# Second-layer FFN input projections: high and low activation halves side by side in one 512-column matmul, with the two sums added on VectorE

A Trainium2 kernel in raw Bass, reviewed for correctness before it was run.

## The reference

~~~python
import math
import jax, jax.numpy as jnp
from jax import lax
import numpy as np
D_MODEL = 1024
BATCH = 1
SEQ = 256
DEPTH = 2
CHUNK = 64
HEAD_DIM = 64
N_Q_HEADS = 8
N_KV_HEADS = 2
ATTN_WIDTH = N_Q_HEADS * HEAD_DIM
KV_WIDTH = N_KV_HEADS * HEAD_DIM
WINDOW = 128
WINDOW_CHUNKS = WINDOW // CHUNK
ROPE_DIM = HEAD_DIM // 4
ROPE_THETA = 500000.0
CONV_WIDTH = D_MODEL // 2
CONV_KERNEL = 31
SSM_WIDTH = D_MODEL // 2
SSM_GROUP = 16
SSM_GROUPS = SSM_WIDTH // SSM_GROUP
SSM_STATE = 64
N_BRANCH = 3
D_FF = -(-8 * D_MODEL // (3 * 256)) * 256
EPS = 1e-6
DT_MIN = 1e-3
DT_MAX = 1e-1
NEG_INF = -1e30
OFF_K = ATTN_WIDTH
OFF_V = OFF_K + KV_WIDTH
OFF_CA = OFF_V + KV_WIDTH
OFF_CB = OFF_CA + CONV_WIDTH
OFF_SU = OFF_CB + CONV_WIDTH
OFF_G = OFF_SU + SSM_WIDTH
IN_WIDTH = OFF_G + N_BRANCH * D_MODEL
kernel_name = "hybrid_swa_conformer_s5_adaln_trunk"
def rmsnorm(x, g):
    xf = x.astype(jnp.float32)
    y = xf * lax.rsqrt(jnp.mean(xf * xf, axis=-1, keepdims=True) + EPS)
    return (y * g.astype(jnp.float32)).astype(x.dtype)
def layernorm(x, g, b):
    xf = x.astype(jnp.float32)
    mu = jnp.mean(xf, axis=-1, keepdims=True)
    xc = xf - mu
    var = jnp.mean(xc * xc, axis=-1, keepdims=True)
    y = xc * lax.rsqrt(var + EPS) * g.astype(jnp.float32) + b.astype(jnp.float32)
    return y.astype(x.dtype)
def rope_tables(positions):
    inv = ROPE_THETA ** (-jnp.arange(0, ROPE_DIM, 2, dtype=jnp.float32) / ROPE_DIM)
    ang = positions.astype(jnp.float32)[..., None] * inv
    return jnp.cos(ang), jnp.sin(ang)
def apply_partial_rope(t, cos, sin):
    half = ROPE_DIM // 2
    tf = t.astype(jnp.float32)
    t1 = tf[..., :half]
    t2 = tf[..., half:ROPE_DIM]
    cc = cos[:, :, None, :]
    ss = sin[:, :, None, :]
    out = jnp.concatenate([t1 * cc - t2 * ss, t2 * cc + t1 * ss, tf[..., ROPE_DIM:]], axis=-1)
    return out.astype(t.dtype)
def sliding_window_attention(q, k, v, sinks):
    bsz, s = q.shape[0], q.shape[1]
    nc = s // CHUNK
    rep = N_Q_HEADS // N_KV_HEADS
    qc = q.astype(jnp.float32).reshape(bsz, nc, CHUNK, N_KV_HEADS, rep, HEAD_DIM)
    pad = (WINDOW_CHUNKS - 1) * CHUNK
    def band(t):
        tp = jnp.pad(t.astype(jnp.float32), ((0, 0), (pad, 0), (0, 0), (0, 0)))
        tcb = tp.reshape(bsz, nc + WINDOW_CHUNKS - 1, CHUNK, N_KV_HEADS, HEAD_DIM)
        return jnp.concatenate([tcb[:, j:j + nc] for j in range(WINDOW_CHUNKS)], axis=2)
    kb = band(k)
    vb = band(v)
    scores = jnp.einsum('bcqgrd,bckgd->bgrcqk', qc, kb) * (HEAD_DIM ** -0.5)
    slot_chunk = jnp.arange(WINDOW)[None, :] // CHUNK
    valid = (jnp.arange(nc)[:, None] + slot_chunk - (WINDOW_CHUNKS - 1)) >= 0
    scores = jnp.where(valid[None, None, None, :, None, :], scores, NEG_INF)
    sink = sinks.astype(jnp.float32).reshape(N_KV_HEADS, rep)[None, :, :, None, None, None]
    sink = jnp.broadcast_to(sink, scores.shape[:-1] + (1,))
    probs = jax.nn.softmax(jnp.concatenate([scores, sink], axis=-1), axis=-1)[..., :WINDOW]
    out = jnp.einsum('bgrcqk,bckgd->bcqgrd', probs, vb)
    return out.reshape(bsz, s, ATTN_WIDTH).astype(q.dtype)
def conformer_conv(a, b, w_dw, b_dw, ln_g, ln_b, w_pw):
    u = a * jax.nn.sigmoid(b)
    y = lax.conv_general_dilated(
        u, w_dw[:, None, :].astype(u.dtype), window_strides=(1,),
        padding=[(CONV_KERNEL - 1, 0)],
        dimension_numbers=('NWC', 'WIO', 'NWC'),
        feature_group_count=CONV_WIDTH) + b_dw
    y = jax.nn.silu(layernorm(y, ln_g, ln_b))
    return y @ w_pw
def s5_ssm(u, a_re, a_im, log_dt, b_re, b_im, c_re, c_im, d_skip, w_glu_a, w_glu_b):
    bsz, s = u.shape[0], u.shape[1]
    uf = u.astype(jnp.float32).reshape(bsz, s, SSM_GROUPS, SSM_GROUP)
    dt = jnp.exp(log_dt.astype(jnp.float32))[:, None]
    ar = a_re.astype(jnp.float32)
    ai = a_im.astype(jnp.float32)
    mag = jnp.exp(dt * ar)
    abar_re = mag * jnp.cos(dt * ai)
    abar_im = mag * jnp.sin(dt * ai)
    num_re = abar_re - 1.0
    num_im = abar_im
    den = ar * ar + ai * ai
    f_re = (num_re * ar + num_im * ai) / den
    f_im = (num_im * ar - num_re * ai) / den
    br = b_re.astype(jnp.float32)
    bi = b_im.astype(jnp.float32)
    bb_re = f_re[..., None] * br - f_im[..., None] * bi
    bb_im = f_re[..., None] * bi + f_im[..., None] * br
    bu_re = jnp.einsum('bsgi,gpi->bsgp', uf, bb_re)
    bu_im = jnp.einsum('bsgi,gpi->bsgp', uf, bb_im)
    at_re = jnp.broadcast_to(abar_re[None, None], (1, s, SSM_GROUPS, SSM_STATE))
    at_im = jnp.broadcast_to(abar_im[None, None], (1, s, SSM_GROUPS, SSM_STATE))
    def combine(left, right):
        alr, ali, blr, bli = left
        arr, ari, brr, bri = right
        return (arr * alr - ari * ali,
                arr * ali + ari * alr,
                arr * blr - ari * bli + brr,
                arr * bli + ari * blr + bri)
    _, _, h_re, h_im = lax.associative_scan(combine, (at_re, at_im, bu_re, bu_im), axis=1)
    y = (jnp.einsum('bsgp,gop->bsgo', h_re, c_re.astype(jnp.float32))
         - jnp.einsum('bsgp,gop->bsgo', h_im, c_im.astype(jnp.float32)))
    y = y.reshape(bsz, s, SSM_WIDTH) + d_skip.astype(jnp.float32) * u.astype(jnp.float32)
    y = y.astype(u.dtype)
    return (y @ w_glu_a) * jax.nn.sigmoid(y @ w_glu_b)
def setup_inputs(seed: int = 0) -> dict:
    key = jax.random.key(seed)
    ks = jax.random.split(key, 32)
    def nrm(k, shape, scale):
        return jax.random.normal(k, shape, jnp.float32) * scale
    L, D = DEPTH, D_MODEL
    x = nrm(ks[0], (BATCH, SEQ, D), 1.0)
    c = nrm(ks[1], (BATCH, D), 1.0)
    offsets = jax.random.randint(ks[2], (BATCH, 1), 0, 8192, dtype=jnp.int32)
    positions = offsets + jnp.arange(SEQ, dtype=jnp.int32)[None, :]
    n_idx = jnp.arange(SSM_STATE, dtype=jnp.float32)
    log_dt = jax.random.uniform(ks[3], (L, SSM_GROUPS), jnp.float32, math.log(DT_MIN), math.log(DT_MAX))
    return {
        "x": x,
        "c": c,
        "positions": positions,
        "w_mod": nrm(ks[4], (L, D, 6 * D), 0.5 * D ** -0.5),
        "b_mod": nrm(ks[5], (L, 6 * D), 0.02),
        "norm1_g": 1.0 + nrm(ks[6], (L, D), 0.02),
        "w_in": nrm(ks[7], (L, D, IN_WIDTH), D ** -0.5),
        "attn_sinks": nrm(ks[8], (L, N_Q_HEADS), 1.0),
        "w_attn_o": nrm(ks[9], (L, ATTN_WIDTH, D), ATTN_WIDTH ** -0.5),
        "conv_dw_w": nrm(ks[10], (L, CONV_KERNEL, CONV_WIDTH), CONV_KERNEL ** -0.5),
        "conv_dw_b": nrm(ks[11], (L, CONV_WIDTH), 0.02),
        "conv_ln_g": 1.0 + nrm(ks[12], (L, CONV_WIDTH), 0.02),
        "conv_ln_b": nrm(ks[13], (L, CONV_WIDTH), 0.02),
        "conv_pw_w": nrm(ks[14], (L, CONV_WIDTH, D), CONV_WIDTH ** -0.5),
        "ssm_a_re": -0.5 + nrm(ks[15], (L, SSM_GROUPS, SSM_STATE), 0.01),
        "ssm_a_im": jnp.pi * n_idx[None, None, :] + nrm(ks[16], (L, SSM_GROUPS, SSM_STATE), 0.01),
        "ssm_log_dt": log_dt,
        "ssm_b_re": nrm(ks[17], (L, SSM_GROUPS, SSM_STATE, SSM_GROUP), (2 * SSM_GROUP) ** -0.5),
        "ssm_b_im": nrm(ks[18], (L, SSM_GROUPS, SSM_STATE, SSM_GROUP), (2 * SSM_GROUP) ** -0.5),
        "ssm_c_re": nrm(ks[19], (L, SSM_GROUPS, SSM_GROUP, SSM_STATE), (2 * SSM_STATE) ** -0.5),
        "ssm_c_im": nrm(ks[20], (L, SSM_GROUPS, SSM_GROUP, SSM_STATE), (2 * SSM_STATE) ** -0.5),
        "ssm_d": nrm(ks[21], (L, SSM_WIDTH), 0.5),
        "ssm_glu_a": nrm(ks[22], (L, SSM_WIDTH, D), SSM_WIDTH ** -0.5),
        "ssm_glu_b": nrm(ks[23], (L, SSM_WIDTH, D), SSM_WIDTH ** -0.5),
        "w_out": nrm(ks[24], (L, D, D), D ** -0.5),
        "norm2_g": 1.0 + nrm(ks[25], (L, D), 0.02),
        "w_ffn_in": nrm(ks[26], (L, D, 2 * D_FF), D ** -0.5),
        "w_ffn_out": nrm(ks[27], (L, D_FF, D), D_FF ** -0.5),
        "final_norm_g": 1.0 + nrm(ks[28], (D,), 0.02),
    }
def reference(x, c, positions, w_mod, b_mod, norm1_g, w_in, attn_sinks, w_attn_o,
              conv_dw_w, conv_dw_b, conv_ln_g, conv_ln_b, conv_pw_w,
              ssm_a_re, ssm_a_im, ssm_log_dt, ssm_b_re, ssm_b_im, ssm_c_re, ssm_c_im, ssm_d,
              ssm_glu_a, ssm_glu_b, w_out, norm2_g, w_ffn_in, w_ffn_out, final_norm_g):
    bsz, s, _ = x.shape
    cos, sin = rope_tables(positions)
    c_act = jax.nn.silu(c)
    for l in range(DEPTH):
        mod = (c_act @ w_mod[l] + b_mod[l])[:, None, :]
        sh1, sc1, g1, sh2, sc2, g2 = jnp.split(mod, 6, axis=-1)
        h = rmsnorm(x, norm1_g[l]) * (1.0 + sc1) + sh1
        proj = h @ w_in[l]
        q, k, v, ca, cb, su, gates = jnp.split(
            proj, [OFF_K, OFF_V, OFF_CA, OFF_CB, OFF_SU, OFF_G], axis=-1)
        q = apply_partial_rope(q.reshape(bsz, s, N_Q_HEADS, HEAD_DIM), cos, sin)
        k = apply_partial_rope(k.reshape(bsz, s, N_KV_HEADS, HEAD_DIM), cos, sin)
        v = v.reshape(bsz, s, N_KV_HEADS, HEAD_DIM)
        y_attn = sliding_window_attention(q, k, v, attn_sinks[l]) @ w_attn_o[l]
        y_conv = conformer_conv(ca, cb, conv_dw_w[l], conv_dw_b[l], conv_ln_g[l], conv_ln_b[l], conv_pw_w[l])
        y_ssm = s5_ssm(su, ssm_a_re[l], ssm_a_im[l], ssm_log_dt[l], ssm_b_re[l], ssm_b_im[l],
                       ssm_c_re[l], ssm_c_im[l], ssm_d[l], ssm_glu_a[l], ssm_glu_b[l])
        gate_a, gate_c, gate_s = jnp.split(jax.nn.sigmoid(gates), N_BRANCH, axis=-1)
        mixed = gate_a * y_attn + gate_c * y_conv + gate_s * y_ssm
        x = x + g1 * (mixed @ w_out[l])
        h2 = rmsnorm(x, norm2_g[l]) * (1.0 + sc2) + sh2
        gu = h2 @ w_ffn_in[l]
        f_gate, f_up = jnp.split(gu, 2, axis=-1)
        x = x + g2 * ((jax.nn.silu(f_gate) * f_up) @ w_ffn_out[l])
    return rmsnorm(x, final_norm_g)
_drawn_inputs = setup_inputs
def setup_inputs(seed=0):
    import zlib
    import numpy as np
    out = dict(_drawn_inputs(seed))
    spreads = {}
    factors = {'norm1_g': 8.0,
     'attn_sinks': 8.0,
     'conv_dw_b': 8.0,
     'conv_ln_g': 8.0,
     'conv_ln_b': 8.0,
     'ssm_a_re': 64.0,
     'ssm_a_im': 48.72,
     'ssm_log_dt': 56.576,
     'ssm_b_re': 64.0,
     'ssm_b_im': 64.0,
     'ssm_c_re': 64.0,
     'ssm_c_im': 64.0,
     'ssm_glu_b': 3.305,
     'norm2_g': 6.314,
     'final_norm_g': 7.471}
    for name, (base, spread) in spreads.items():
        noise = np.random.default_rng([zlib.crc32(name.encode()), seed]).standard_normal(out[name].shape)
        drawn = base * np.exp(spread * noise) if base else spread * noise
        out[name] = __import__('jax').numpy.asarray(drawn.astype(out[name].dtype))
    for name, factor in factors.items():
        out[name] = (out[name] * factor).astype(out[name].dtype)
    return out
~~~

## The kernel before

This version passed the check below.

Parts that the change does not touch are left out, as marked.

~~~python
from contextlib import ExitStack
import numpy as np
import concourse.bass as bass
from concourse import mybir
ALU = mybir.AluOpType
ACT = mybir.ActivationFunctionType
F32 = mybir.dt.float32
F32R = mybir.dt.float32r
I32 = mybir.dt.int32
AX_X = mybir.AxisListType.X
P = 128
D = 1024
T = 256
DEPTH = 2
DK = D // P
HEAD = 64
NQ = 8
NKV = 2
CHUNK = 64
KEYS = 128
TAPS = 31
PAD = TAPS - 1
CW = 512
CT = CW // P
ST = 16
GROUP = 16
STEPS = 4
NC = T // STEPS
DFF = 2816
FK = DFF // P
EPS = 1e-6
NEG = -1e30
ROPE_DIM = 16
THETA = 500000.0
OFF_K, OFF_V, OFF_CA, OFF_CB, OFF_SU, OFF_G = 512, 640, 768, 1280, 1792, 2304
BC = 256
MODC = 2048
ROUND = 12582912.0
TWO_PI = 6.283185307179586
PI_LOW = float(np.nextafter(np.float32(np.pi), np.float32(0)))
# ... lines 41 to 56 left out
NAMES = block_names()
NB = len(NAMES)
AT = {name: i for i, name in enumerate(NAMES)}
PAIRED, SINGLE = ("gs", "ga", "gc", "wo"), ("gla", "glb", "ao", "cp")
TILES = T // P
# ... lines 62 to 65 left out
UNITS = UNIT0[NB]
NF = FK // 2
WIDE = range(AT[("glb", 0)], AT[("wo", 0)])
# ... lines 69 to 85 left out
BANK_OF, BEFORE = plan_banks()
H_PER_LAYER, H0 = 2 * DK + 4, {"su": 0, "wo": DK, "fg": DK + 4}
Z_AT = (11, 6)
SSM_AT = [{z + 1: 0, z + 4: 1} for z in Z_AT]
STEP_TERMS = [(a, j) for a in range(2) for j in reversed(range(STEPS))]
SSM_IN_AT = [{8: STEP_TERMS[0:2], 9: STEP_TERMS[2:4], 10: STEP_TERMS[4:8]}, {5: STEP_TERMS[0:4], 6: STEP_TERMS[4:8]}]
SSM_OUT_AT = [{z + 5: 0, z + 9: 1} for z in Z_AT]
SSM_Y_AT = [z + 10 for z in Z_AT]
SSM_HI_AT, SSM_LO_AT = [z + 11 for z in Z_AT], [z + 13 for z in Z_AT]
ROPE_AT, V_TURN_AT = 17, 20
PROBS_LAG = 3
SCORES_AT = {19 + 3 * r: r for r in range(4)}
PROBS_AT = {t + PROBS_LAG: r for t, r in SCORES_AT.items()}
ATTEND_AT = {t + PROBS_LAG + 1: r for t, r in SCORES_AT.items()}
ATT_SPLIT_AT = 2 * AT[("ga", 0)] + 1
TAP_COLUMNS_AT = 10
UC_PAD_AT = 11
CONV_PIECES = [(19, 20, 22, 23, 25, 27, 28, 30, 31, 33, 35, 36, 38, 39, 41, 43), (14, 15, 19, 20, 22, 24, 26, 28, 30, 31, 33, 35, 37, 39, 41, 43)]
CONV_AT = [{t: divmod(n, 8) for n, t in enumerate(ts)} for ts in CONV_PIECES]
CONV_MEAN_AT, CONV_VAR_AT = 46, 48
NORM_MODS = 2
MOD_AT = {0: {5 + 3 * (n // 2) + n % 2: (1, n) for n in range(DK)} | {19 + 3 * (n // 2) + n % 2: (2, n) for n in range(DK)}}
MOD_AT[1] = {i: m for i, m in MOD_AT[0].items() if m[0] == 2}
BEFORE_NORM = (AT[("wo", 3)], NB - 1)
MIX_TURN_AT = {2 * AT[("cp", 1)] + 1: (0, 1), 2 * AT[("wo", 0)]: (2,), 2 * AT[("wo", 0)] + 1: (3,)}
PREP_AT = AT[("fg", 1)]
ACC_AT = {i: (1, ng, NORM_MODS + n) for ng, places in enumerate(((41, 42, 43, 44, 46, 47), (53, 56, 58, 59, 61, 62)))
          for n, i in enumerate(places)}
SUM_AT = {49: (1, 0), 64: (1, 1)}
ROUNDS = 2 * STEPS + 2
B_AT = [{}, {PREP_AT + 2: (0,), PREP_AT + 4: (1,)}]
ROUND_AT = [{2: (0, 1), 5: (2, 3), 6: (4, 5), 7: (6, 7), 8: (8, 9)}, {2 * (PREP_AT + 5 + n) + 1: (n,) for n in range(ROUNDS)}]
TABLE_AT = [None, 2 * (PREP_AT + 10)]
POWERS_AT = [[7, 9], [2 * (PREP_AT + 15), 2 * (PREP_AT + 17)]]
B_SPREAD_AT = [{0: 0, 2: 1}, {PREP_AT + 3: 0, PREP_AT + 5: 1}]
C_SPREAD_AT = [{3: 0, 4: 1}, {PREP_AT + 15: 0, PREP_AT + 17: 1}]
TAPS_AT = [11, 2 * (PREP_AT + 19)]
DECAY_AT = [12, 2 * (PREP_AT + 20)]
N_LOADS = {"q": 4, "ao": 2}
N_RAW, N_HI, N_LO = 4, 3, 2
AHEAD = 2
# ... lines 127 to 160 left out
ITEMS, SLOT, LANDED, AFTER = plan_loads()
ACC_NO = {("mod", *m): n for n, m in enumerate(ACC_AT.values())}
PE_MODS = [x for x in ITEMS if x[0] == "mod" and x not in ACC_NO]
SUM_NO = [3 * DK + NORM_MODS + n for n in range(2)]
def mod_no(item):
    return PE_MODS.index(item) + sum(PE_MODS.index(item) >= 3 * DK + NORM_MODS for _ in SUM_NO)
MOD_ENDS = [DK, 2 * DK, 3 * DK, SUM_NO[0] + 1, SUM_NO[1] + 1 + NORM_MODS, SUM_NO[1] + 1 + NORM_MODS + DK]
LO_NO = {}
# ... lines 169 to 171 left out
N_ROWS = 9
PIECES = [[(0, 0, 512), (0, 512, 1024), (1, 0, 512), (1, 512, 1024)],
          [(0, 0, 512), (1, 0, 512), (0, 512, 1024), (1, 512, 768), (1, 768, 1024)]]
ROOT_OF = [{1: 0, 3: 1}, {2: 0, 4: 1}]
def before_norm(n, even, odd):
    return even * ((n + 1) // 2) + odd * (n // 2)
class Steps:
    def __init__(self, sem):
        self.sem, self.n = sem, 0
    def __call__(self, ins):
        self.n += 1
        ins.then_inc(self.sem, 1)
        return self.n
def trunk(nc, A, out):
    with ExitStack() as ctx:
        def sb(name, shape, dt=F32):
            return ctx.enter_context(nc.sbuf_tensor(name, shape, dt))
        def sem(name):
            return ctx.enter_context(nc.semaphore(name))
        bank = [ctx.enter_context(nc.psum_tensor(f"bank{n}", [P, 512], F32)) for n in range(8)]
        b_mod, b_y = bank[2], bank[3]
        b_z = bank[4:8]
        b_out = bank[4:6]
        b_s, b_t = bank[6], bank[7]
        raw = [sb(f"raw{n}", [P, 2048]) for n in range(N_RAW)]
        whi = [sb(f"whi{n}", [P, 2048], F32R) for n in range(N_HI)]
        wlo = [sb(f"wlo{n}", [P, 2048], F32R) for n in range(N_LO)]
        x = sb("x", [P, TILES, D])
        h = sb("h", [P, DK, T])
        hhi = sb("hhi", [P, DK, T], F32R)
        hlo = sb("hlo", [P, DK, T], F32R)
        gate = sb("gate", [P, DK, T])
        gates = gate[:, :, :].rearrange("p a b -> p (a b)").rearrange("p (t n) -> p t n", t=TILES)
        bhi = sb("bhi", [P, 4, T], F32R)
        blo = sb("blo", [P, 4, T], F32R)
        blx = sb("blx", [P, 2 * STEPS * CT * P])
        ca = sb("ca", [P, 2, STEPS, ST, 2 * GROUP])
        kf = sb("kf", [P, CT, STEPS, P])
        ctab = sb("ctab", [P, 4, CT, NC])
        stab = sb("stab", [P, 4, CT, NC])
        decay = sb("decay", [P, 4, CT, NC])
        prod = sb("prod", [P, 4, T])
        m = gate[:, 4:8, :]
        u_ssm = sb("u_ssm", [P, CT, T])
        ys = u_ssm
# ... lines 217 to 297 left out
        mixed, mixt_ready, wo_read, fo_read, s_final_g = (
            sem(n) for n in "mixed mixt_ready wo_read fo_read final_g_landed".split())
        u_ready, z_ready, z_used, s_ready, y_ready, y_used, ys_hi, ys_lo = (
            sem(n) for n in "u_ready z_ready z_used s_ready y_ready y_used ys_hi ys_lo".split())
        qk_ready, rot_ready, rope_ready, vt_ready, v_ready = (
            sem(n) for n in "qk_ready rot_ready rope_ready vt_ready v_ready".split())
        sc_ready, mx_ready, ex_ready, den_ready, pr_ready, pt_ready, pt_copied, pv_ready, at_copied, at_hi, at_lo = (
            sem(n) for n in "sc_ready mx_ready ex_ready den_ready pr_ready pt_ready pt_copied pv_ready at_copied at_hi at_lo".split())
        sigb_ready, uc_ready, first_tap, conv_ready, csum_ready, mean_ready, cent_ready, csq_ready, cvar_ready, cstd_ready, cnorm_ready, csilu_ready, c_hi, c_lo = (
            sem(n) for n in "sigb_ready uc_ready first_tap conv_ready csum_ready mean_ready cent_ready csq_ready cvar_ready cstd_ready cnorm_ready csilu_ready c_hi c_lo".split())
        gate_ready, ao_read, cp_read, glsig_ready, gl_read, gl_mixed = (
            sem(n) for n in "gate_ready ao_read cp_read glsig_ready gl_read gl_mixed".split())
        x_mid, x_next, silu_ready, act_ready, act_hi, act_lo, ffn_sum = (
            sem(n) for n in "x_mid x_next silu_ready act_ready act_hi act_lo ffn_sum".split())
        prep_exp, prep_ang, prep_sin, bc_src, bc_tr, bc_cp, ca_ready, kt_ready, kf_zero, kf_ready = (
            sem(n) for n in "prep_exp prep_ang prep_sin bc_src bc_tr bc_cp ca_ready kt_ready kf_zero kf_ready".split())
        pos_copied, rope_ang, rope_sin, tab_ang, tab_sin, tab_ready = (
            sem(n) for n in "pos_copied rope_ang rope_sin tab_ang tab_sin tab_ready".split())
        wo_half, fin_pool, fin_ready, scaled_pool, fin_act, fin_dve = (
            sem(n) for n in "wo_half fin_pool fin_ready scaled_pool fin_act fin_dve".split())
        w_in, w_ffn_in = A["w_in"], A["w_ffn_in"]
        def by_k(w, l):
            return w[l].rearrange("(k p) n -> p k n", p=P)
        def landed_in(item):
            return raw[SLOT[item]][:, :], s_land[SLOT[item]], LANDED[item]
        def turned_x(n, k):
            b = (1, 3, 4, 5) if n and n % 2 == 0 else (4, 5, 6, 7)
            return bank[b[k // 2]][:, (k % 2) * T:(k % 2 + 1) * T]
        def rinv_bank(n):
            return bank[1 if n == 0 else 3 if n % 2 else 6]
        def round_bank(l, n):
            return b_y if l else (b_y, b_mod)[n % 2]
        gate_row = nc.dram_tensor("gate_row", (2 * DEPTH, D), F32, kind="Internal").ap()
        def x_final(n, p):
            return (x_mid, 5 * (n // 2) + p + 1) if n % 2 else (x_next, 4 * (n // 2 - 1) + p + 1)
        block = ctx.enter_context(nc.Block())
        def spread_gate(eng, l, ng):
            eng.wait_ge(s_ready, 2 * l + 2)
            eng.wait_ge(ys_lo, l + 1)
            eng.wait_ge(g_row, 16 * (2 * l + ng))
            eng.dma_start(g1 if ng == 1 else g2, gate_row[2 * l + ng - 1].rearrange("(o n) -> o n", o=1).to_broadcast([P, D])).then_inc(g_ready, 16)
        def store_gate(eng, l, ng):
            eng.wait_ge(mod_row, 3 * l + ng + 1)
            r = 64 * (ng - 1)
            eng.dma_start(gate_row[2 * l + ng - 1].rearrange("(q n) -> q n", q=2), modrow[r:r + 64:32, :]).then_inc(g_row, 16)
# ... lines 343 to 361 left out
        def load_bias(eng, l, ng):
            eng.dma_start(modrow[0:P:32, :],
                          A["b_mod"][l, ng * MODC:(ng + 1) * MODC].rearrange("(q n) -> q n", q=4)).then_inc(s_bias, 16)
        def late_constants(eng):
            eng.dma_start(rot[:, :], A["c_rot"]).then_inc(s_const2, 16)
# ... lines 367 to 448 left out
        def _(pe):
# ... lines 450 to 473 left out
            def mod_block(l, ng, k):
# ... lines 475 to 479 left out
                elif k == 0 and (l, ng) != (1, 1):
                    pe.wait_ge(mod_ready, 3 * l + ng)
                    if (l, ng) == (0, 1):
                        pe.wait_ge(bc_cp, ROUNDS)
# ... lines 484 to 487 left out
            def mod_sum(l, ng):
                pe.wait_ge(s_modacc, (DK - NORM_MODS) * (ng + 1))
                if ng:
                    pe.wait_ge(mod_ready, 3 * l + ng)
                for q in range(4):
                    last = mm(b_mod[32 * q:32 * q + 32, :], ones[:, 0:32], modacc[:, q * 512:(q + 1) * 512],
# ... lines 494 to 513 left out
            def spread_rinv(n, t):
# ... lines 515 to 517 left out
                mm(rinv_bank(n)[:, t * P:(t + 1) * P], ones[:, :], rinv[:, t * P:(t + 1) * P], start=True, stop=True,
                   skip_group_check=True).then_inc(rinv_spread, 1)
            def mix_turn(l, g):
                pe.wait_ge(mixed, 4 * l + g + 1)
# ... lines 522 to 625 left out
            def prep_round(l, n):
# ... lines 627 to 637 left out
                elif n:
                    pe.wait_ge(mod_ready, 1)
                else:
                    pe.wait_ge(vec_cp, 1)
# ... lines 642 to 665 left out
            def main_block(l, i, middle):
                kind, n = NAMES[i]
                mi = l * NB + i
                W, V = whi[mi % N_HI], wlo[mi % N_LO]
# ... lines 670 to 675 left out
                if n == 0 and kind in ("su", "fg"):
# ... lines 677 to 689 left out
                    for k in range(DK):
                        pe.wait_ge(hlo_ready, h0 + k + 1)
                        for c in range(2):
                            last = mm(o[:, c * T:(c + 1) * T], w8[0][:, k, c * P:(c + 1) * P], hlo[:, k, :], start=False, stop=(k == DK - 1),
                                      skip_group_check=True)
                    last.then_inc(s_unit, 1)
                elif kind in SINGLE:
                    if n == 0 and kind != "gla":
                        pe.wait_ge({"ao": at_lo, "cp": c_lo, "glb": ys_lo}[kind], l + 1)
                    for t in range(TILES):
                        o = unit_bank(l, i, t)
                        tok = slice(t * P, (t + 1) * P)
                        for k in range(4):
                            last = hi_lo(o[:, :], bhi[:, k, tok], blo[:, k, tok], w4[0][:, k, :], w4[1][:, k, :], k == 0, k == 3)
                        last.then_inc(s_unit, 1)
                        if t == 0:
                            middle()
                elif kind in PAIRED:
                    part = n % 2
                    for t in range(TILES):
# ... lines 710 to 722 left out
                        if part:
                            last.then_inc(s_unit, 1)
                        if t == 0:
                            middle()
                    if not part:
                        last.then_inc(s_unit, 1)
                elif kind == "fo":
                    w2 = [w[:, :].rearrange("p (k n) -> p k n", k=2) for w in (W, V)]
                    pe.wait_ge(act_lo, l * NF + n + 1)
                    for t in range(TILES):
                        tok = slice(t * P, (t + 1) * P)
                        for half in range(2):
                            cols = slice(half * 512, (half + 1) * 512)
                            for k in range(2):
                                a = (n % 2) * 2 + k
                                last = hi_lo(bank[4 + 2 * t + half][:, :], bhi[:, a, tok], blo[:, a, tok], w2[0][:, k, cols], w2[1][:, k, cols],
                                             n == 0 and k == 0, n == NF - 1 and k == 1)
                            if n == NF - 1 and (t, half) != (TILES - 1, 1):
                                last.then_inc(ffn_sum, 1)
                        if t == 0:
                            middle()
                    last.then_inc(s_unit, 1)
                else:
                    o = unit_bank(l, i)
                    for c in range(2):
                        for k in range(DK):
                            st = [w[:, k, c * P:(c + 1) * P] for w in w8]
                            last = hi_lo(o[:, c * T:(c + 1) * T], st[0], st[1], hhi[:, k, :], hlo[:, k, :], k == 0, k == DK - 1)
                        if c == 0:
                            middle()
                    last.then_inc(s_unit, 1)
            def small_columns(l):
                pe.wait_ge(s_rows[l], 16 * N_ROWS)
                pe.wait_ge(ldt_spread, l + 1)
                if l:
                    pe.wait_ge(rinv_copied, 2 * l)
                nc.tensor.transpose(b_y[:, 0:VROWS], rows, ident[0:VROWS, 0:VROWS])
                last = nc.tensor.transpose(b_y[:, P:P + ST], ldtr, ident[0:ST, 0:ST])
# ... lines 761 to 803 left out
            pe.wait_ge(s_c, 16)
            nc.tensor.transpose(b_mod[:, 0:DK], crow[:, :], ident[0:DK, 0:DK]).then_inc(c_tr, 1)
            for k in range(DK):
                mod_block(0, 0, k)
# ... lines 808 to 865 left out
        def _(pool):
# ... lines 867 to 877 left out
            for l in range(DEPTH):
                for i in range(NB):
# ... lines 880 to 883 left out
                    if mi >= N_LO:
                        pool.wait_ge(s_unit, used(mi - N_LO))
                    nc.gpsimd.tensor_tensor(wlo[mi % N_LO][:, :], raw[SLOT[("main", l, i)]][:, :], whi[mi % N_HI][:, :].bitcast(F32),
                                            ALU.subtract).then_inc(s_lo["pool"], 1)
# ... lines 888 to 896 left out
        def _(act):
            step = Steps(s_act)
            fn = nc.scalar.activation
            def halves(ap):
                return ap.rearrange("p (c t) -> p c t", c=2)
            def hi(mi):
# ... lines 903 to 906 left out
                if mi >= N_HI:
                    act.wait_ge(s_unit, used(mi - N_HI))
                fn(whi[mi % N_HI][:, :], raw[SLOT[item]][:, :], ACT.Copy).then_inc(s_hi, 1)
            def unit(l, i, n=0):
                act.wait_ge(s_unit, l * UNITS + UNIT0[i] + n + 1)
                return bank[BANK_OF[(l, i, n)]][:, :]
            def square(n, p):
# ... lines 914 to 936 left out
            def norm_hi(n, k0, k1):
                shift = M_SH2 if n % 2 else M_SH1
                for k in range(k0, k1):
                    act.wait_ge(h_full, DK * n + k + 1)
                    fn(hhi[:, k, :], h[:, k, :], ACT.Identity, bias=modv[:, shift + k:shift + k + 1]).then_inc(hhi_ready, 1)
            def rinv_copy(n):
                act.wait_ge(rinv_spread, TILES * (n + 1))
                fn(rinv_rows[:, :], rinv_bank(n)[:, 0:T], ACT.Copy).then_inc(rinv_copied, 1)
            def mix_hi(l, g):
                n, t = divmod(g, TILES)
                act.wait_ge(mixt_ready, 4 * l + g + 1)
                fn(hhi[:, 4 * n:4 * n + 4, t * P:(t + 1) * P], (b_s, b_t)[g % 2][:, :].rearrange("p (k q) -> p k q", k=4), ACT.Copy).then_inc(hhi_ready, 1)
            def prep(l):
                act.wait_ge(vec_cp, l + 1)
# ... lines 951 to 1031 left out
            def att_hi(l):
                act.wait_ge(at_copied, 4 * (l + 1))
                act.wait_ge(s_unit, used(l * NB + AT[("gla", 1)]))
                fn(bhi[:, :, :], att, ACT.Copy).then_inc(at_hi, 1)
            def conv_mean(l):
# ... lines 1037 to 1040 left out
            def conv_silu(l):
# ... lines 1042 to 1047 left out
                act.wait_ge(csilu_ready, l + 1)
                act.wait_ge(s_unit, used(l * NB + AT[("ao", 1)]))
                fn(bhi[:, :, :], yc[:, :, :], ACT.Copy).then_inc(c_hi, 1)
            def ssm_hi(l):
# ... lines 1052 to 1054 left out
            def post(l, i):
# ... lines 1056 to 1060 left out
                elif kind == "q":
                    fn(qT[:, two, :], halves(unit(l, i)), ACT.Copy).then_inc(qk_ready, 1)
                elif kind == "kv":
                    b = unit(l, i)
                    fn(kT[:, :], b[:, 0:T], ACT.Copy)
                    fn(vT[:, :], b[:, T:2 * T], ACT.Copy).then_inc(qk_ready, 1)
                elif kind == "cb":
                    if 2 * l + n:
                        act.wait_ge(uc_ready, 2 * l + n)
                    fn(tmp[:, :, :], halves(unit(l, i)), ACT.Sigmoid).then_inc(sigb_ready, 1)
                elif kind in ("ga", "gc", "gs"):
                    if n % 2 == 0:
                        return
                    u = n // 2
                    for t in range(TILES):
                        act.wait_ge(s_unit, l * UNITS + UNIT0[i] + t + 1)
                        if kind == "gs":
                            act.wait_ge(ca_ready, 2 * (l + 1))
                            act.wait_ge(rope_ready, 3 * (l + 1))
                        else:
                            act.wait_ge(gl_mixed if kind == "ga" else ao_read, 4 * l + 2 * u + t + 1)
                        fn(gates[:, t, u * 512:(u + 1) * 512], bank[BANK_OF[(l, i - 1, t)]][:, :], ACT.Sigmoid).then_inc(gate_ready, 1)
                elif kind == "glb":
                    for t in range(TILES):
                        b = unit(l, i, t)
                        if n:
                            act.wait_ge(gl_read, 4 * l + t + 1)
                        fn(prod[:, 2 * t:2 * t + 2, :], halves(b), ACT.Sigmoid).then_inc(glsig_ready, 1)
                elif kind == "fg":
                    b = unit(l, i)
                    if n >= 2:
                        act.wait_ge(act_lo, l * NF + n - 1)
                    a = 2 * (n % 2)
                    fn(gate[:, a:a + 2, :], halves(b), ACT.Silu).then_inc(silu_ready, 1)
                elif kind == "wo":
                    for p in {1: (0, 1), 3: (2, 3, 4)}.get(n, ()):
                        mean_square(2 * l + 1, p)
                elif kind == "fu":
                    act.wait_ge(act_ready, l * NF + n + 1)
                    if n >= 2:
                        act.wait_ge(s_unit, used(l * NB + AT[("fo", n - 2)]))
                    a = 2 * (n % 2)
                    fn(bhi[:, a:a + 2, :], gate[:, a:a + 2, :], ACT.Copy).then_inc(act_hi, 1)
            def side(l, t):
                if t - 2 in SCORES_AT:
                    softmax_scale(l, SCORES_AT[t - 2])
# ... lines 1107 to 1142 left out
            act.wait_ge(c_tr, 1)
            fn(cact[:, :], b_mod[:, 0:DK], ACT.Silu).then_inc(silu_c, 1)
            act.wait_ge(s_const, 32)
            for p in range(4):
# ... lines 1147 to 1153 left out
            for l in range(DEPTH):
                for i in range(NB):
# ... lines 1156 to 1166 left out
                    if (l, i) == (0, 2):
                        act.wait_ge(rope_ang, 1)
                        fn(sinr[:, :], tmp[:, 0, :], ACT.Sin)
                        fn(cosr[:, :], tmp[:, 0, :], ACT.Sin, scale=0.5).then_inc(rope_sin, 1)
                    post(l, i)
                    if l == 0:
# ... lines 1173 to 1189 left out
        def _(dve):
            step = Steps(s_dve)
            V = nc.vector
# ... lines 1193 to 1196 left out
            def rows4(ap, n):
                return ap.rearrange("p (o t) -> p o t", o=1).to_broadcast([P, n, T])
            def halves(ap):
                return ap.rearrange("p (c t) -> p c t", c=2)
            def flat(ap):
                return ap[:, :, :].rearrange("p a b -> p (a b)")
            def lo(mi, half=None):
# ... lines 1204 to 1206 left out
                if mi >= N_LO:
                    dve.wait_ge(s_unit, used(mi - N_LO))
                n = slice(0, 2048) if half is None else slice(1024 * half, 1024 * half + 1024)
                part = V.tensor_tensor(wlo[mi % N_LO][:, n], raw[SLOT[("main", *divmod(mi, NB))]][:, n], whi[mi % N_HI][:, n].bitcast(F32),
                                       ALU.subtract)
                if half != 0:
                    part.then_inc(s_lo["dve"], 1)
            def unit(l, i, n=0):
                dve.wait_ge(s_unit, l * UNITS + UNIT0[i] + n + 1)
                return bank[BANK_OF[(l, i, n)]][:, :]
            def reduce_angle(dst, src, k):
# ... lines 1218 to 1223 left out
            EARLY = ("ao", "cp", "gla", "wo")
# ... lines 1225 to 1273 left out
            def b_source(l, a):
# ... lines 1275 to 1287 left out
                then(tt(x1, inputs(1 - a), factor(1), ALU.mult))
                tt(x0, x0, x1, (ALU.subtract, ALU.add)[a]).then_inc(b_ready, 1)
            def c_powers(l, a):
                if (l, a) == (1, 0):
# ... lines 1292 to 1305 left out
                then(tt(x1, outputs(1 - a), power(1), ALU.mult))
                tt(x0, x0, x1, (ALU.add, ALU.subtract)[a]).then_inc(cc_ready, 1)
            def by_chunk(ap):
                return ap.rearrange("p (c q) -> p q c", q=4).rearrange("p q (c o) -> p q c o", o=1).to_broadcast([P, 4, CT, NC])
# ... lines 1310 to 1320 left out
            def mod_vectors(l, ng):
                n = 3 * l + ng
                dve.wait_ge(mod_tr, n + 1)
                c0 = 16 * ng
                V.tensor_copy(modv[:, c0:c0 + 16].rearrange("p (q j) -> p j q", q=4), b_mod[:, :].rearrange("p (j r) -> p j r", j=4)[:, :, 0:P:32]).then_inc(mod_ready, 1)
                dve.wait_ge(mod_ready, n + 1)
                if ng != 1:
                    s, m0, r0 = (scale1, M_SC1, R_N1) if ng == 0 else (scale2, M_SC2, R_N2)
# ... lines 1329 to 1331 left out
            def mod_bias(n):
                dve.wait_ge(s_bias, 16 * (n + 1))
                dve.wait_ge(s_modused, MOD_ENDS[n])
                tt(modrow[:, :], b_mod[:, :], modrow[:, :], ALU.add).then_inc(mod_row, 1)
            def mod_accumulate(l, ng, k):
                item = ("mod", l, ng, k)
                weights, landed, value = landed_in(item)
                w = cact[:, k:k + 1]
                if k == NORM_MODS:
                    if ng == 0:
                        dve.wait_ge(hhi_ready, H0["fg"] + DK)
                        dve.wait_ge(bc_src, 2 * l + 2)
                    else:
# ... lines 1345 to 1359 left out
            def norm(l, kind, n, s, shift):
                h0 = H_PER_LAYER * l + H0[kind]
                dve.wait_ge(xt_ready, 4 * n + 4)
                dve.wait_ge(rinv_copied, n + 1)
                for k in range(DK):
                    V.scalar_tensor_tensor(out=h[:, k, :], in0=turned_x(n, k), scalar=s[:, k:k + 1], in1=rinv_rows[:, :],
# ... lines 1366 to 1368 left out
                for k in range(DK):
                    dve.wait_ge(hhi_ready, h0 + k + 1)
                    V.scalar_tensor_tensor(out=hlo[:, k, :], in0=h[:, k, :], scalar=modv[:, shift + k:shift + k + 1],
                                           in1=hhi[:, k, :].bitcast(F32), op0=ALU.add, op1=ALU.subtract).then_inc(hlo_ready, 1)
            def mix_lo(l, g):
                n, t = divmod(g, TILES)
                dve.wait_ge(hhi_ready, H_PER_LAYER * l + H0["wo"] + g + 1)
                tok = slice(t * P, (t + 1) * P)
                tt(hlo[:, 4 * n:4 * n + 4, tok], (b_s, b_t)[g % 2][:, :].rearrange("p (k q) -> p k q", k=4),
                   hhi[:, 4 * n:4 * n + 4, tok].bitcast(F32), ALU.subtract).then_inc(hlo_ready, 1)
            def rope(l, c):
                dve.wait_ge(rot_ready, 3 * l + c + 1)
# ... lines 1381 to 1384 left out
                then(V.tensor_tensor(q, q, rows4(cosr[:, :], w), ALU.mult))
                V.tensor_tensor(q, q, rtmp[:, 0:w, :], ALU.add).then_inc(rope_ready, 1)
                dve.wait_ge(rope_ready, 3 * l + c + 1)
            def softmax_max(l, r):
# ... lines 1389 to 1406 left out
            def ssm(l, half):
# ... lines 1408 to 1436 left out
                step(tt(s[:, 0], c2[:, 0], s2[:, 1], ALU.subtract))
                tt(s[:, 1], s2[:, 0], c2[:, 1], ALU.add).then_inc(s_ready, 1)
            def ssm_y(l):
                dve.wait_ge(y_ready, 2 * (l + 1))
# ... lines 1441 to 1459 left out
                V.tensor_tensor(yc[:, :, :], yc[:, :, :], rows4(mean[:, :], 4), ALU.subtract).then_inc(cent_ready, 1)
            def conv_norm(l):
                dve.wait_ge(cstd_ready, l + 1)
                then(V.reciprocal(mean[:, :], mean[:, :]))
                V.tensor_tensor(yc[:, :, :], yc[:, :, :], rows4(mean[:, :], 4), ALU.mult).then_inc(cnorm_ready, 1)
                dve.wait_ge(c_hi, l + 1)
                V.tensor_tensor(blo[:, :, :], yc[:, :, :], bhi[:, :, :].bitcast(F32), ALU.subtract).then_inc(c_lo, 1)
            def ssm_lo(l):
                dve.wait_ge(ys_hi, l + 1)
                in_time = "p k (n j) -> p k n j"
                tt(blo[:, :, :].rearrange(in_time, j=STEPS), ys[:, :, :].rearrange("p k (j n) -> p k n j", j=STEPS),
                   bhi[:, :, :].bitcast(F32).rearrange(in_time, j=STEPS), ALU.subtract).then_inc(ys_lo, 1)
            def post(l, i, parts=(0, 1)):
                kind, n = NAMES[i]
                if kind == "ca":
                    b = unit(l, i)
                    dve.wait_ge(sigb_ready, 2 * l + n + 1)
                    V.tensor_tensor(uc[:, 2 * n:2 * n + 2, PAD:PAD + T], halves(b), tmp[:, :, :], ALU.mult).then_inc(uc_ready, 1)
                    dve.wait_ge(uc_ready, 2 * l + n + 1)
                elif kind in ("ao", "cp", "gla"):
                    for t in parts:
                        cols = slice(n * 512, (n + 1) * 512)
                        v = 4 * l + 2 * n + t + 1
                        b = unit(l, i, t)
                        if t == 0 and n == 0:
                            dve.wait_ge(gate_ready, 12 * l + {"gla": 4, "ao": 8, "cp": 12}[kind])
                        if kind == "gla":
                            dve.wait_ge(glsig_ready, v)
                            tt(tmp[:, :, :], halves(b), prod[:, 2 * t:2 * t + 2, :], ALU.mult).then_inc(gl_read, 1)
                            dve.wait_ge(gl_read, v)
                            tt(mix[:, t, cols], flat(tmp), gates[:, t, cols], ALU.mult).then_inc(gl_mixed, 1)
                            dve.wait_ge(gl_mixed, v)
                        elif kind == "ao":
                            tt(flat(tmp), b, gates[:, t, cols], ALU.mult).then_inc(ao_read, 1)
                            dve.wait_ge(ao_read, v)
                            then(tt(mix[:, t, cols], mix[:, t, cols], flat(tmp), ALU.add))
                        else:
                            tt(flat(tmp), b, gates[:, t, cols], ALU.mult).then_inc(cp_read, 1)
                            dve.wait_ge(cp_read, v)
                            tt(mix[:, t, cols], mix[:, t, cols], flat(tmp), ALU.add).then_inc(mixed, 1)
                            dve.wait_ge(mixed, v)
                elif kind == "wo":
# ... lines 1502 to 1504 left out
                    for p in [p for p in range(5) if PIECES[1][p][1] // 512 == u and PIECES[1][p][0] in parts]:
# ... lines 1506 to 1509 left out
                        else:
                            dve.wait_ge(s_unit, l * UNITS + UNIT0[i] + t + 1)
                        if p == 0:
                            dve.wait_ge(g_ready, 16 * (2 * l + 1))
                        b = b_y if p == 4 else bank[BANK_OF[(l, i - 1, t)]]
                        tt(flat(tmp)[:, 0:c1 - c0], b[:, 0:c1 - c0], g1[:, c0:c1], ALU.mult).then_inc(wo_read, 1)
                        dve.wait_ge(wo_read, v)
                        tt(x[:, t, c0:c1], x[:, t, c0:c1], flat(tmp)[:, 0:c1 - c0], ALU.add).then_inc(x_mid, 1)
                        dve.wait_ge(x_mid, v)
                        if p == 3:
                            root(2 * l + 1, 0)
                elif kind == "fu":
                    b = unit(l, i)
                    a = slice(2 * (n % 2), 2 * (n % 2) + 2)
                    v = l * NF + n + 1
                    dve.wait_ge(silu_ready, v)
                    V.tensor_tensor(gate[:, a, :], halves(b), gate[:, a, :], ALU.mult).then_inc(act_ready, 1)
                    dve.wait_ge(act_hi, v)
                    V.tensor_tensor(blo[:, a, :], gate[:, a, :], bhi[:, a, :].bitcast(F32), ALU.subtract).then_inc(act_lo, 1)
                elif kind == "fo" and n == NF - 1:
                    dve.wait_ge(g_ready, 16 * (2 * l + 2))
                    for p, (t, c0, c1) in enumerate(PIECES[0]):
                        v = 4 * l + p + 1
                        if p < 3:
                            dve.wait_ge(ffn_sum, 3 * l + p + 1)
                        else:
                            dve.wait_ge(s_unit, used(l * NB + i))
                        tt(flat(tmp), bank[4 + p][:, :], g2[:, c0:c1], ALU.mult).then_inc(fo_read, 1)
                        dve.wait_ge(fo_read, v)
                        tt(x[:, t, c0:c1], x[:, t, c0:c1], flat(tmp), ALU.add).then_inc(x_next, 1)
                        dve.wait_ge(x_next, v)
                        if p == 2:
                            root(2 * l + 2, 0)
# ... lines 1543 to 1553 left out
            def small_vectors_in(l):
# ... lines 1555 to 1557 left out
                V.tensor_copy(vec[l][:, :], b_y[:, 0:VROWS])
                V.tensor_copy(ldv[l][:, :], b_y[:, P:P + ST]).then_inc(vec_cp, 1)
            def taps_in(l):
                dve.wait_ge(tap_tr, l + 1)
                V.tensor_copy(tapv[l][:, :, :], b_y[:, 256:384].rearrange("p (c k) -> p c k", c=CT)[:, :, 0:TAPS]).then_inc(tap_cp, 1)
            def side(l, t):
                if l == 0 and t == TAP_COLUMNS_AT:
# ... lines 1565 to 1620 left out
            for l in range(DEPTH):
                for i in range(NB):
# ... lines 1623 to 1630 left out
                    if (l, i) == (0, 2):
                        dve.wait_ge(s_const2, 16 * 3)
                        then(V.tensor_copy(tmp[:, 1, :], posi))
                        then(V.tensor_scalar(tmp[:, 1, :], tmp[:, 1, :], consts[:, 6:7], None, ALU.mult))
                        reduce_angle(tmp[:, 0, :], tmp[:, 1, :], kT[:, :]).then_inc(rope_ang, 1)
                        dve.wait_ge(rope_sin, 1)
                        then(V.tensor_tensor(cosr[:, :], cosr[:, :], cosr[:, :], ALU.mult))
                        then(V.tensor_scalar(cosr[:, :], cosr[:, :], -2.0, 1.0, ALU.mult, ALU.add))
                    if l + 1 < DEPTH:
                        if i == PREP_AT - 1:
                            small_vectors_in(l + 1)
                            taps_in(l + 1)
                        if i == PREP_AT:
                            discretize(l + 1)
                        if i == PREP_AT + 1:
                            b_factor(l + 1)
                    if l + 1 < DEPTH and NAMES[i] == ("wo", 2):
                        spread_ldt(l + 1)
                    if i < NB - 1 and NAMES[i] != ("wo", 3):
                        lo(l * NB + i + AHEAD, 0 if i == NB - 2 else None)
                    if (l, i) == (0, 0):
                        b_source(0, 1)
                    if l + 1 < DEPTH and i in B_AT[l + 1]:
                        b_source(l + 1, B_AT[l + 1][i][0])
                    post(l, i, (1,) if NAMES[i][0] in EARLY else (0, 1))
                    for m3 in acc_at(l, i):
                        mod_accumulate(*m3)
                    if NAMES[i] == ("wo", 3):
                        lo(l * NB + i + AHEAD, 0)
                        root(2 * l + 1, 1)
                        lo(l * NB + i + AHEAD, 1)
# ... lines 1662 to 1668 left out
_INS = ("x", "c", "positions", "w_mod", "b_mod", "norm1_g", "w_in", "attn_sinks", "w_attn_o", "conv_dw_w", "conv_dw_b",
# ... lines 1670 to 1691 left out
def kernel(**inputs):
# ... lines 1693 to 1696 left out
    A = {n: nc.dram_tensor(f"in_{n}", a.shape, mybir.dt.from_np(a.dtype), kind="ExternalInput").ap() for n, a in arrays.items()}
    out = nc.dram_tensor("out_0", (1, T, D), F32, kind="ExternalOutput").ap()
# ... lines 1699 to 1702 left out
~~~

## The change

The FFN gate and up projections of the last layer build each product from three float32r terms: high by high, low weight by high, and high weight by low activation. Storing `hhi` and `hlo` next to each other in `hb` lets one 512-column matmul take both activation halves against the same high weights. The low-weight term is added to the first 256 columns only. Each 128-column half of a block gets its own PSUM bank, and VectorE adds the two sides into `gate` or `tmp`, starting on the first half while TensorE works on the second.

~~~diff
--- before.py
+++ after.py
@@ -197,10 +197,10 @@
         whi = [sb(f"whi{n}", [P, 2048], F32R) for n in range(N_HI)]
         wlo = [sb(f"wlo{n}", [P, 2048], F32R) for n in range(N_LO)]
         x = sb("x", [P, TILES, D])
         h = sb("h", [P, DK, T])
-        hhi = sb("hhi", [P, DK, T], F32R)
-        hlo = sb("hlo", [P, DK, T], F32R)
+        hb = sb("hb", [P, DK, 2 * T], F32R)
+        hhi, hlo = hb[:, :, 0:T], hb[:, :, T:2 * T]
         gate = sb("gate", [P, DK, T])
         gates = gate[:, :, :].rearrange("p a b -> p (a b)").rearrange("p (t n) -> p t n", t=TILES)
         bhi = sb("bhi", [P, 4, T], F32R)
         blo = sb("blo", [P, 4, T], F32R)
@@ -306,10 +306,10 @@
         sigb_ready, uc_ready, first_tap, conv_ready, csum_ready, mean_ready, cent_ready, csq_ready, cvar_ready, cstd_ready, cnorm_ready, csilu_ready, c_hi, c_lo = (
             sem(n) for n in "sigb_ready uc_ready first_tap conv_ready csum_ready mean_ready cent_ready csq_ready cvar_ready cstd_ready cnorm_ready csilu_ready c_hi c_lo".split())
         gate_ready, ao_read, cp_read, glsig_ready, gl_read, gl_mixed = (
             sem(n) for n in "gate_ready ao_read cp_read glsig_ready gl_read gl_mixed".split())
-        x_mid, x_next, silu_ready, act_ready, act_hi, act_lo, ffn_sum = (
-            sem(n) for n in "x_mid x_next silu_ready act_ready act_hi act_lo ffn_sum".split())
+        x_mid, x_next, silu_ready, act_ready, act_hi, act_lo, ffn_sum, ffn_half, ffn_read = (
+            sem(n) for n in "x_mid x_next silu_ready act_ready act_hi act_lo ffn_sum ffn_half ffn_read".split())
         prep_exp, prep_ang, prep_sin, bc_src, bc_tr, bc_cp, ca_ready, kt_ready, kf_zero, kf_ready = (
             sem(n) for n in "prep_exp prep_ang prep_sin bc_src bc_tr bc_cp ca_ready kt_ready kf_zero kf_ready".split())
         pos_copied, rope_ang, rope_sin, tab_ang, tab_sin, tab_ready = (
             sem(n) for n in "pos_copied rope_ang rope_sin tab_ang tab_sin tab_ready".split())
@@ -326,8 +326,15 @@
         def rinv_bank(n):
             return bank[1 if n == 0 else 3 if n % 2 else 6]
         def round_bank(l, n):
             return b_y if l else (b_y, b_mod)[n % 2]
+        def side_by_side(l, i):
+            return l == DEPTH - 1 and NAMES[i][0] in ("fg", "fu") and NAMES[i] != ("fg", 0)
+        def pair_banks(i):
+            return (bank[0], bank[1]) if NAMES[i][0] == "fg" else (b_mod, b_y)
+        def pair_no(i):
+            kind, n = NAMES[i]
+            return 2 * n - 1 + (kind == "fu")
         gate_row = nc.dram_tensor("gate_row", (2 * DEPTH, D), F32, kind="Internal").ap()
         def x_final(n, p):
             return (x_mid, 5 * (n // 2) + p + 1) if n % 2 else (x_next, 4 * (n // 2 - 1) + p + 1)
         block = ctx.enter_context(nc.Block())
@@ -741,8 +748,26 @@
                                 last.then_inc(ffn_sum, 1)
                         if t == 0:
                             middle()
                     last.then_inc(s_unit, 1)
+                elif side_by_side(l, i):
+                    o, j = pair_banks(i), pair_no(i)
+                    for c in range(2):
+                        if j == 0 and c == 0:
+                            pe.wait_ge(mod_ready, 3 * DEPTH)
+                            pe.wait_ge(rinv_copied, 2 * DEPTH)
+                        elif j == 1 and c == 0:
+                            pe.wait_ge(silu_ready, NF * l + 1)
+                        elif j > 1:
+                            pe.wait_ge(ffn_read, 2 * (j - 2) + c + 1)
+                        for k in range(DK):
+                            mm(o[c][:, :], w8[0][:, k, c * P:(c + 1) * P], hb[:, k, :], start=(k == 0), stop=False, skip_group_check=True)
+                            last = mm(o[c][:, 0:T], w8[1][:, k, c * P:(c + 1) * P], hhi[:, k, :], start=False, stop=(k == DK - 1),
+                                      skip_group_check=True)
+                        if c == 0:
+                            last.then_inc(ffn_half, 1)
+                            middle()
+                    last.then_inc(s_unit, 1)
                 else:
                     o = unit_bank(l, i)
                     for c in range(2):
                         for k in range(DK):
@@ -1086,13 +1111,17 @@
                         if n:
                             act.wait_ge(gl_read, 4 * l + t + 1)
                         fn(prod[:, 2 * t:2 * t + 2, :], halves(b), ACT.Sigmoid).then_inc(glsig_ready, 1)
                 elif kind == "fg":
-                    b = unit(l, i)
-                    if n >= 2:
-                        act.wait_ge(act_lo, l * NF + n - 1)
                     a = 2 * (n % 2)
-                    fn(gate[:, a:a + 2, :], halves(b), ACT.Silu).then_inc(silu_ready, 1)
+                    if side_by_side(l, i):
+                        act.wait_ge(ffn_read, 2 * pair_no(i) + 2)
+                        b = gate[:, a:a + 2, :]
+                    else:
+                        b = halves(unit(l, i))
+                        if n >= 2:
+                            act.wait_ge(act_lo, l * NF + n - 1)
+                    fn(gate[:, a:a + 2, :], b, ACT.Silu).then_inc(silu_ready, 1)
                 elif kind == "wo":
                     for p in {1: (0, 1), 3: (2, 3, 4)}.get(n, ()):
                         mean_square(2 * l + 1, p)
                 elif kind == "fu":
@@ -1468,10 +1497,21 @@
                 dve.wait_ge(ys_hi, l + 1)
                 in_time = "p k (n j) -> p k n j"
                 tt(blo[:, :, :].rearrange(in_time, j=STEPS), ys[:, :, :].rearrange("p k (j n) -> p k n j", j=STEPS),
                    bhi[:, :, :].bitcast(F32).rearrange(in_time, j=STEPS), ALU.subtract).then_inc(ys_lo, 1)
+            def add_sides(l, i, c):
+                kind, n = NAMES[i]
+                if c == 0:
+                    dve.wait_ge(ffn_half, pair_no(i) + 1)
+                else:
+                    dve.wait_ge(s_unit, l * UNITS + UNIT0[i] + 1)
+                b = pair_banks(i)[c]
+                o = tmp[:, c, :] if kind == "fu" else gate[:, 2 * (n % 2) + c, :]
+                V.tensor_reduce(o, b[:, :].rearrange("p (s t) -> p t s", s=2), AX_X, ALU.add).then_inc(ffn_read, 1)
             def post(l, i, parts=(0, 1)):
                 kind, n = NAMES[i]
+                if side_by_side(l, i):
+                    add_sides(l, i, 1)
                 if kind == "ca":
                     b = unit(l, i)
                     dve.wait_ge(sigb_ready, 2 * l + n + 1)
                     V.tensor_tensor(uc[:, 2 * n:2 * n + 2, PAD:PAD + T], halves(b), tmp[:, :, :], ALU.mult).then_inc(uc_ready, 1)
@@ -1518,13 +1558,17 @@
                         dve.wait_ge(x_mid, v)
                         if p == 3:
                             root(2 * l + 1, 0)
                 elif kind == "fu":
-                    b = unit(l, i)
                     a = slice(2 * (n % 2), 2 * (n % 2) + 2)
                     v = l * NF + n + 1
+                    if side_by_side(l, i):
+                        dve.wait_ge(ffn_read, 2 * pair_no(i) + 2)
+                        b = tmp[:, :, :]
+                    else:
+                        b = halves(unit(l, i))
                     dve.wait_ge(silu_ready, v)
-                    V.tensor_tensor(gate[:, a, :], halves(b), gate[:, a, :], ALU.mult).then_inc(act_ready, 1)
+                    V.tensor_tensor(gate[:, a, :], b, gate[:, a, :], ALU.mult).then_inc(act_ready, 1)
                     dve.wait_ge(act_hi, v)
                     V.tensor_tensor(blo[:, a, :], gate[:, a, :], bhi[:, a, :].bitcast(F32), ALU.subtract).then_inc(act_lo, 1)
                 elif kind == "fo" and n == NF - 1:
                     dve.wait_ge(g_ready, 16 * (2 * l + 2))
@@ -1645,8 +1689,10 @@
                         if i == PREP_AT + 1:
                             b_factor(l + 1)
                     if l + 1 < DEPTH and NAMES[i] == ("wo", 2):
                         spread_ldt(l + 1)
+                    if side_by_side(l, i):
+                        add_sides(l, i, 0)
                     if i < NB - 1 and NAMES[i] != ("wo", 3):
                         lo(l * NB + i + AHEAD, 0 if i == NB - 2 else None)
                     if (l, i) == (0, 0):
                         b_source(0, 1)
~~~

## The check

The check is the build for the chip, then a run in the instruction-level simulator with its race detector on. The run must end, and the outputs must be finite and agree with the reference within bounds. The ways it can end:

A. it passes
B. a data race: two accesses to the same memory (SBUF, PSUM or DRAM) that nothing orders, a PSUM bank conflict among them
C. a semaphore race: a wait that different increments can meet, or an increment or clear that is not ordered with a wait and can change what the wait sees
D. deadlock or hang: instructions wait on each other for ever, whether the build finds the cycle, the simulator stops, or the run times out
E. NaN or inf turns up in an output or on the way
F. wrong values: finite, but they differ from the reference by more than the check allows
G. a read of memory that was never written or still holds another tile's data, or an access out of bounds
H. the build refuses the kernel: no space, an operand or instruction that the hardware rules do not allow, or a check of the builder such as low-precision accumulation
I. the chip stops the program with an error

## The review, before the run

**PSUM banks.** `pair_banks` gives `fg` banks 0 and 1 and `fu` banks 2 and 3, while `fo` keeps accumulating in banks 4 to 7. The pairs number fu0=0, fg1=1, fu1=2, up to fu10=20.
- Reuse is two pairs apart. PE waits `ffn_read >= 2*(j-2)+c+1`, and `add_sides` for pair j-2, half c, is exactly that increment. fu1 waits for 1 and then 2; fg2 (j=3) waits for 3 and then 4.
- fu0 has no earlier pair, so it waits `mod_ready` 6, the last `mod_vectors` read of `b_mod`. It also waits `rinv_copied` 4, ScalarE's read of `rinv_bank(3)`, which is bank 3. The `wo` piece in `b_y` is older still: `x_mid` feeds the norm.
- fg1 waits for `silu_ready` of fg0. That suffices if fg0's planned bank is 0 or 1. The plan is out of sight, but banks 2 and 3 carry modulation and prep work in the first layer's FFN.
- VectorE reads one bank of a pair while PE writes the other, so no collision arises.

**Accumulation.** The first matmul with `start=(k == 0)` covers all 512 columns, so it clears and sets every bit. The low-weight matmul with `start=False` then adds to columns 0:T. Columns T:2T never see `stop=True`. The Trainium skill's PSUM page says the last flag has no effect, and `skip_group_check=True` is passed. Each output fits one bank.

**Semaphore counts.** `ffn_half` rises once per pair, on PE alone. `ffn_read` rises twice per pair, on VectorE alone. `s_unit` still rises once per block. The ScalarE wait `2 * pair_no(i) + 2` is the second sum of that pair. Each counter has a single incrementing engine.

**`gate` slot reuse.** VectorE now writes `gate` for fg(n), and ScalarE's old `act_lo` wait is gone on this path. The slot was last read for fu(n-2), by ScalarE into `bhi` and by VectorE into `blo`.
- VectorE has already waited on `act_hi` for the ScalarE read.
- `ffn_half` comes from PE. The placement of side work fits fo(n-2) preceding fg(n), and `fo` waits on `act_lo`.
- VectorE's `ffn_read` wait in fu(n-1) covers its own read in any case, since the sums it waits for were issued after that read. The in-place Silu follows `ffn_read`, and the multiply follows `silu_ready`.

**`tmp`.** fu writes `tmp[:, c, :]`, then waits on `ffn_read` before reading it. The next write to `tmp` comes after `act_hi`, which follows the multiply's `act_ready`. The `wo` and last `fo` uses are on the same engine and fenced by waits.

**Deadlock.** VectorE's order is sum 0, `lo(i+2)`, sum 1.
- `lo(i+2)` needs block i finished on PE. For j > 1, block i needs only sums of pair j-2 and weights prepared earlier; pairs 0 and 1 have the waits on earlier steps named above instead of the sums.
- ScalarE's fg step now depends on a VectorE step behind `lo(i+2)`, so `hi(i+2)` must precede `post(i)` on ScalarE. That loop body is hidden. The old fu step already had the same dependency through `act_ready`, so the order must hold.

**Layout.** `hhi` and `hlo` become views of `hb` with the same total size and dtype. Visible uses slice rows or token ranges and bitcast at equal width, which works on strided views. A hidden use that flattens either buffer would fail the build. Ready counts are safe, because fg0 has already waited for every `hlo` row.

**Reduction.** `"p (s t) -> p t s"` reduces two elements per output from one PSUM source, with fp32 output of 256 columns. All three product terms are kept; only the rounding order changes.

**Least trusted place.** The hidden parts deserve the least trust: other uses of `hhi`/`hlo`, fg0's planned bank, and the argument order of `tensor_reduce`. The visible code is consistent with all three being right.

Chances: A 82%, B 5%, C 1%, D 3%, E 1%, F 2%, G 1%, H 4%, I 1%.

Forecast: A

## The result

The version passed the check. It also gave the right result on a Trainium2 chip.

## An earlier try

An earlier version of this change was refused by the build:

~~~text
AssertionError: tensor_tensor: in0 and in1 cannot both be in PSUM; an instruction reads at most one non-scalar input from PSUM (copy one to SBUF first)
  line 1745, in kernel: trunk(nc, A, out)
  line 1218, in trunk: @block.vector
  line 1694, in _: add_sides(l, i, 0)
  line 1509, in add_sides: tt(o, b[:, 0:T], b[:, T:2 * T], ALU.add).then_inc(ffn_read, 1)
~~~

From that version to this one:

~~~diff
--- before.py
+++ after.py
@@ -1500,19 +1500,19 @@
                    bhi[:, :, :].bitcast(F32).rearrange(in_time, j=STEPS), ALU.subtract).then_inc(ys_lo, 1)
             def add_sides(l, i, c):
                 kind, n = NAMES[i]
                 if c == 0:
                     dve.wait_ge(ffn_half, pair_no(i) + 1)
                 else:
                     dve.wait_ge(s_unit, l * UNITS + UNIT0[i] + 1)
                 b = pair_banks(i)[c]
                 o = tmp[:, c, :] if kind == "fu" else gate[:, 2 * (n % 2) + c, :]
-                tt(o, b[:, 0:T], b[:, T:2 * T], ALU.add).then_inc(ffn_read, 1)
+                V.tensor_reduce(o, b[:, :].rearrange("p (s t) -> p t s", s=2), AX_X, ALU.add).then_inc(ffn_read, 1)
             def post(l, i, parts=(0, 1)):
                 kind, n = NAMES[i]
                 if side_by_side(l, i):
                     add_sides(l, i, 1)
                 if kind == "ca":
                     b = unit(l, i)
                     dve.wait_ge(sigb_ready, 2 * l + n + 1)
                     V.tensor_tensor(uc[:, 2 * n:2 * n + 2, PAD:PAD + T], halves(b), tmp[:, :, :], ALU.mult).then_inc(uc_ready, 1)
                     dve.wait_ge(uc_ready, 2 * l + n + 1)
~~~

## Which parts matter

Each of these was run through the same check:

- the change without its part at lines 1090 to 1094 (from `b = unit(l, i)`) of the kernel before: failed with a data race ("PsumBankConflict: PSUM bank conflict (core 0): Activation READ(bank0) and the earlier DVE READ(bank0) both use PSUM bank 0, partitions 0-31, and nothing orders them: the earlier instruction is DVE instruction #840 and engine Activation is only synchronized with DVE instructions through #838. Two engines may not access one 2048-byte PSUM bank within the same 32-partition quadrant at the same time, reads included and whether or not their bytes overlap (here partitions 0-127 on DVE and 0-127 on Activation): the bank is one single-ported RAM per partition an")

## Why

**ScalarE and the pair banks.** In the last layer VectorE is the only reader of the new pairs. The `fg` step now waits `act.wait_ge(ffn_read, 2 * pair_no(i) + 2)` and takes `b = gate[:, a:a + 2, :]`, so Silu works in SBUF on the finished sums.

The run with this part left out decides its role. ScalarE then read a planned bank, which was bank 0, released only by `s_unit` and, for later blocks, an old `act_lo` count. A VectorE read of bank 0 was unordered with it, and the detector reported a bank conflict. Two reads are enough for one. By the code the values would also have been wrong there: a half of that bank holds one side of a sum, not one 128-column half of the block (not run).

**One PSUM operand.** The earlier try added `b[:, 0:T]` and `b[:, T:2 * T]` with `tensor_tensor`, and the build refused it because both inputs lay in PSUM. The present line gives `V.tensor_reduce` one view, `b[:, :].rearrange("p (s t) -> p t s", s=2)`. It adds the same two elements for each output and reads one operand.

**Bank reuse by TensorE.** Pairs alternate between banks 2, 3 and banks 0, 1, so a bank returns two pairs later.
- `pe.wait_ge(ffn_read, 2 * (j - 2) + c + 1)` names exactly the sum that emptied it. For j=3 the waits are 3 and 4, the two sums of pair 1. A value one lower would no longer name that sum; whether some other wait would still hold TensorE back is not shown (not run).
- Pair 0 waits for `mod_ready` 6 and `rinv_copied` 4, which close the older readers of `b_mod` and `b_y`.
- Pair 1 waits for the Silu of `fg` 0.

**Within a pair.** `ffn_half` follows the last matmul into `o[0]`, and the pair's next matmuls go to `o[1]`. The early sum and the later matmuls therefore use different banks.

**Accumulation.** The first wide matmul has `start=(k == 0)` over all 512 columns. The low-weight matmul then adds to columns 0:T with `start=False`. Had the narrow matmul carried a start flag, it would have cleared the written bits of the whole bank. By the PSUM page of the Trainium skill, the next wide matmul would then overwrite columns T:2T instead of adding (not run).

**`gate` and `tmp`.** Dropping the `act_lo` wait on ScalarE is sound because VectorE is now the first writer of the slot. In `post` for fu(n-2), VectorE waits on `act_hi`, so ScalarE's copy has finished. VectorE's own last read, the `blo` subtraction, is covered by VectorE's `ffn_read` wait in fu(n-1), since the sums it waits for were issued after that read. In these `fu` blocks `tmp` is read after `dve.wait_ge(ffn_read, 2 * pair_no(i) + 2)`, and is written again after `act_hi`, which follows the multiply.

**Progress.** `lo(i+2)` waits for block i to leave its `wlo` slot. If block i is a pair, the sums it waits for are those from two pairs back, which VectorE issued earlier, so they and this wait close no cycle.

**What is not settled.** The TensorE waits were not left out one by one, so no run shows that each is needed. The conflict report shows bank 0 as the planned bank of some `fg` block, but does not say which, so the bank of `fg` 0 rests on the pass. The order of `hi` and `post` on ScalarE is in lines left out above; the pass shows that no cycle arose. No timing is shown.

## On a chip

This version also gave the right result on a Trainium2 chip, so for the run shown little stays open beyond timing, which nothing shown covers. The written bits that the mixed 512- and 256-column accumulation relies on are described from chip measurements in the PSUM page of the Trainium skill. One right run does not show that every interleaving of the engines was exercised; for that the argument rests on the waits in the code.

## The review in hindsight

The forecast was right. The step that decided it was counting `ffn_read` as two increments per pair from one engine, then matching `2*(j-2)+c+1` on TensorE and `2 * pair_no(i) + 2` on ScalarE to named sums. The review also looked for the reader that the removed `act_lo` wait had protected, and found VectorE's waits on `act_hi` and `ffn_read` in its place.

It rightly made the safety of pair 1 conditional on the planned bank of `fg` 0, which is in lines left out above.

Two points were thin. The review treated the ScalarE wait as a count and as the order of the in-place Silu. It did not say that taking `b` from `gate` removes ScalarE's PSUM read in these blocks, and the run without that part failed on exactly this. It noted that the reduction reads "from one PSUM source" but did not draw out that the plainer two-input add is not allowed, which is what the earlier try ran into.

The sentence "The placement of side work fits fo(n-2) preceding fg(n)" is a guess about order. The conclusion did not need it, since VectorE's waits on `act_hi` and, in fu(n-1), on `ffn_read` close that hazard.

## What to carry to other kernels

When a change gives a PSUM bank a new reader on one engine, find the old reader on the other engine and move or order it: two unordered reads of one bank and 32-partition quadrant from different engines conflict even though nothing is written. To add two parts of PSUM on VectorE, do not pass both as tensor inputs; one strided view into a reduction reads a single operand. When a removed wait guarded a buffer, name the new first writer and check that its own waits cover every earlier reader.
